# A change to a kernel

A Trainium2 kernel in Tile for eight cores. Each change is traced through the code before it is run; then its result is given, and at the end why.

## The inputs

From the reference program:

~~~python
D_MODEL = 1024
BATCH = 1
SEQ = 256
DEPTH = 2
GRID_W = 64
CTX_LEN = 256
N_MIXERS = 2
CHUNK = 128
D_FF = 2816
FFN_RES = 0.5
NORM_EPS = 1e-6
N_MOD = 9
M_HEADS = 8
M_DK = D_MODEL // 16
M_DV = D_MODEL // M_HEADS
M_QK = M_HEADS * M_DK
M_V = M_HEADS * M_DV
CONV_W = 5
M_IN = 2 * M_QK + 2 * M_V + 4 * M_HEADS
M_INIT = -1e30
R_HEADS = 4
R_DK = D_MODEL // R_HEADS
R_DV = 2 * R_DK
R_QK = R_HEADS * R_DK
R_V = R_HEADS * R_DV
R_IN = 2 * R_QK + 2 * R_V
ROPE_BASE = 10000.0
N_A = (DEPTH + 1) // 2
N_B = DEPTH // 2
kernel_name = "hybrid_mlstm_retention_macaron_dit"
F32 = jnp.float32
_drawn_inputs = setup_float32
def setup_float32(seed: int = 0) -> dict:
    key = jax.random.key(0)
    ks = jax.random.split(key, 20)
    nrm = lambda k, shape, s: jax.random.normal(k, shape, F32) * s
    x = nrm(ks[0], (BATCH, SEQ, D_MODEL), 1.0)
    c = nrm(ks[1], (BATCH, D_MODEL), 1.0)
    ctx = nrm(ks[2], (BATCH, CTX_LEN, D_MODEL), 1.0)
    c_ctx = nrm(ks[3], (D_MODEL,), 1.0)
    mod_w = nrm(ks[4], (DEPTH, D_MODEL, N_MOD * D_MODEL), 0.5 * D_MODEL ** -0.5)
    mod_b = nrm(ks[5], (DEPTH, N_MOD * D_MODEL), 0.01)
    norm_g = 1.0 + nrm(ks[6], (DEPTH, 3, D_MODEL), 0.01)
    ffn_w13 = nrm(ks[7], (DEPTH, 2, D_MODEL, 2 * D_FF), D_MODEL ** -0.5)
    ffn_w2 = nrm(ks[8], (DEPTH, 2, D_FF, D_MODEL), D_FF ** -0.5)
    m_w_in = nrm(ks[9], (N_A, D_MODEL, M_IN), D_MODEL ** -0.5)
    f_bias = jnp.linspace(3.0, 6.0, M_HEADS, dtype=F32)
    zero_h = jnp.zeros((M_HEADS,), F32)
    m_gate_b = jnp.concatenate([zero_h, f_bias, zero_h, f_bias]) + nrm(ks[10], (N_A, 4 * M_HEADS), 0.1)
    m_conv_w = nrm(ks[11], (N_A, CONV_W, 2 * M_QK), CONV_W ** -0.5)
    m_norm_g = 1.0 + nrm(ks[12], (N_A, M_V), 0.01)
    m_w_out = nrm(ks[13], (N_A, M_V, D_MODEL), M_V ** -0.5)
    r_w_in = nrm(ks[14], (N_B, D_MODEL, R_IN), D_MODEL ** -0.5)
    decay0 = jnp.log(jnp.exp2(5.0 + jnp.arange(R_HEADS, dtype=F32)) - 1.0)
    r_decay = decay0 + nrm(ks[15], (N_B, 2, R_HEADS), 0.05)
    r_norm_g = 1.0 + nrm(ks[16], (N_B, R_V), 0.01)
    r_w_out = nrm(ks[17], (N_B, R_V, D_MODEL), R_V ** -0.5)
    final_g = 1.0 + nrm(ks[18], (D_MODEL,), 0.01)
    return {"x": x, "c": c, "ctx": ctx, "c_ctx": c_ctx, "mod_w": mod_w, "mod_b": mod_b,
            "norm_g": norm_g, "ffn_w13": ffn_w13, "ffn_w2": ffn_w2, "m_w_in": m_w_in,
            "m_gate_b": m_gate_b, "m_conv_w": m_conv_w, "m_norm_g": m_norm_g, "m_w_out": m_w_out,
            "r_w_in": r_w_in, "r_decay": r_decay, "r_norm_g": r_norm_g, "r_w_out": r_w_out,
            "final_g": final_g}
def setup_float32(seed=0):
    import zlib
    import numpy as np
    out = dict(_drawn_inputs(seed))
    spreads = {}
    factors = {'mod_b': 3.616, 'norm_g': 8.0, 'm_norm_g': 8.0, 'r_norm_g': 8.0, 'final_g': 5.807}
    for name, (base, spread) in spreads.items():
        noise = np.random.default_rng([zlib.crc32(name.encode()), seed]).standard_normal(out[name].shape)
        drawn = base * np.exp(spread * noise) if base else spread * noise
        out[name] = __import__('jax').numpy.asarray(drawn.astype(out[name].dtype))
    for name, factor in factors.items():
        out[name] = (out[name] * factor).astype(out[name].dtype)
    return out
def setup_inputs():
    return {k: jnp.asarray(v).astype(jnp.bfloat16) for k, v in setup_float32(0).items()}
~~~

## The kernel

This version passes the check below. Parts that the changes do not touch are left out, as marked.

~~~python
import ml_dtypes
import numpy as np
from concourse import mybir, bass
BF = mybir.dt.bfloat16
F32 = mybir.dt.float32
I32 = mybir.dt.int32
ACT = mybir.ActivationFunctionType
ALU = mybir.AluOpType
G8 = [list(range(8))]
ALL = ("core_a", "core_b", "hbm")
EPS = 1e-6
NEG = -1e30
def input_shard_spec():
    return {
        "x": (None, ALL, None),
        "ctx": (None, ALL, None),
        "ffn_w2": (None, None, ALL, None),
        "m_norm_g": (None, ALL),
        "m_w_out": (None, ALL, None),
        "r_norm_g": (None, ALL),
        "r_w_out": (None, ALL, None),
        "r_decay": (None, None, ("core_a", "core_b")),
    }
def _tables():
    inv = 10000.0 ** (-np.arange(64, dtype=np.float64) / 64)
    t = np.arange(256)
    ang = np.concatenate([inv[:, None] * (t // 64)[None, :], inv[:, None] * (t % 64)[None, :]], axis=0)
    rope = np.stack([np.cos(ang), np.sin(ang)], axis=1).astype(np.float32)
    s = np.arange(128)
    fw = s[:, None] <= s[None, :]
    bw = s[:, None] >= s[None, :]
    eye = np.eye(128)
    con = np.stack([eye, fw, bw], axis=1)
    return rope, con.astype(ml_dtypes.bfloat16)
def kernel(tc, ins, outs):
    nc = tc.nc
# ... lines 37 to 42 left out
    pools = [
        tc.sbuf_pool(name="const", bufs=1),
        tc.sbuf_pool(name="wts", bufs=1),
        tc.sbuf_pool(name="act", bufs=2),
        tc.sbuf_pool(name="tmp", bufs=2),
        tc.psum_pool(name="ps", bufs=2),
    ]
    from contextlib import ExitStack
    with ExitStack() as st:
        cp, wp, ap, tp, pp = [st.enter_context(p) for p in pools]
        dma = nc.sync.dma_start
        def bank(name, n=512, dt=F32, tag="mm", bufs=None):
            if bufs is None:
                return pp.tile([128, n], dt, name=name, tag=tag, bufs=2)
            return pp.tile([128, n], dt, name=name, tag=tag, bufs=bufs)
        sc_raw = cp.tile([128, 2, 8], BF, name="sc_raw")
        nc.scalar.dma_start(out=sc_raw[:, 0, :], in_=ins["c"][0, :].rearrange("(p k) -> p k", k=8))
        nc.scalar.dma_start(out=sc_raw[:, 1, :], in_=ins["c_ctx"][:].rearrange("(p k) -> p k", k=8))
        con = cp.tile([128, 3, 128], BF, name="con")
        dec = cp.tile([128, 2], BF, name="dec")
        tok = cp.tile([64, 1024], BF, name="tok")
        mb6 = cp.tile([6, 384], BF, name="mb6")
        vecs = cp.tile([128, 128], BF, name="vecs")
# ... lines 66 to 70 left out
        def load_mod(l, j, gate):
            w = wp.tile([128, 8, 384], BF, name=f"modw{l}{j}", tag="modw", bufs=3)
            modw[l, j] = w
            gate(w[0:1, 0, 0:1])
            dma(out=w[:], in_=ins["mod_w"][l, :, :].rearrange("(p k) n -> p k n", k=8)[:, :, bass.ds(pid * 384 + 3072 * j, 384)])
        w13, w2 = {}, {}
        def load_w13(l, i, a, gate):
            if a == 0:
                w13[l, i] = wp.tile([128, 8, 2, 352], BF, name=f"w13_{l}{i}", tag="w13", bufs=2)
            w = w13[l, i]
            gate(w[0:1, 0, a, 0:1])
            dma(out=w[:, :, a, :], in_=ins["ffn_w13"][l, i, :, :].rearrange("(k p) (a c) -> p k a c", p=128, a=2)[:, :, a, bass.ds(pid * 352, 352)])
        def load_w2(l, i, gate):
            v = wp.tile([128, 3, 1024], BF, name=f"w2_{l}{i}", tag="w2", bufs=3)
            w2[l, i] = v
            gate(v[0:1, 0, 0:1])
            dma(out=v[:, 0:2, :], in_=ins["ffn_w2"][l, i, 0:256, :].rearrange("(m p) n -> p m n", p=128))
            dma(out=v[0:96, 2, :], in_=ins["ffn_w2"][l, i, 256:352, :])
        wi = ins["m_w_in"][0, :, :].rearrange("(k p) n -> p k n", p=128)
        wqk = wp.tile([128, 8, 128], BF, name="wqk")
        wvog = wp.tile([128, 8, 288], BF, name="wvog")
        gb = cp.tile([128, 4], BF, name="gb")
        cw = cp.tile([128, 5], BF, name="cw")
        mng = cp.tile([128, 1], BF, name="mng")
        wmo = wp.tile([128, 1024], BF, name="wmo")
        def load_qk(gate):
            gate(wqk[0:1, 0, 0:1])
            dma(out=wqk[:, :, 0:64], in_=wi[:, :, bass.ds(pid * 64, 64)])
            dma(out=wqk[:, :, 64:128], in_=wi[:, :, bass.ds(pid * 64 + 512, 64)])
            csrc = ins["m_conv_w"][0, :, :].rearrange("j n -> n j")
            dma(out=cw[0:64, :], in_=csrc[bass.ds(pid * 64, 64), :])
            dma(out=cw[64:128, :], in_=csrc[bass.ds(pid * 64 + 512, 64), :])
        def load_vog(gate):
            gate(wvog[0:1, 0, 0:1])
            dma(out=wvog[:, :, 0:128], in_=wi[:, :, bass.ds(pid * 128 + 1024, 128)])
            dma(out=wvog[:, :, 128:256], in_=wi[:, :, bass.ds(pid * 128 + 2048, 128)])
            dma(out=wvog[:, :, 256:288], in_=wi[:, :, 3072:3104])
            dma(out=gb[:], in_=ins["m_gate_b"][0, :].rearrange("(g h) -> g h", h=8)[:, bass.ds(pid, 1)].rearrange("g h -> (g h)").partition_broadcast(128))
            dma(out=mng[:], in_=ins["m_norm_g"][0, :].rearrange("(p o) -> p o", o=1))
            done.add("vog")
        rope = cp.tile([128, 2, 256], F32, name="rope")
        rng = cp.tile([128, 2], BF, name="rng")
        def load_mo(gate):
            gate(wmo[0:1, 0:1])
            dma(out=wmo[:], in_=ins["m_w_out"][0, :, :])
            dma(out=rng[:], in_=ins["r_norm_g"][0, :].rearrange("(e p) -> p e", p=128))
            dma(out=rope[:], in_=rope_d[:, :].rearrange("p (a b) -> p a b", a=2))
        ri = ins["r_w_in"][0, :, :].rearrange("(k p) n -> p k n", p=128)
        head, half = pid // 2, pid % 2
        wrqk = wp.tile([128, 8, 2, 256], BF, name="wrqk")
        wrv = wp.tile([128, 8, 768], BF, name="wrv")
        wro = wp.tile([128, 2, 1024], BF, name="wro")
        def load_rqk(i, gate):
            gate(wrqk[0:1, 0, i, 0:1])
            dma(out=wrqk[:, :, i, :], in_=ri[:, :, bass.ds(head * 256 + 1024 * i, 256)])
        def load_rv(i, gate):
            gate(wrv[0:1, 0, i * 256:i * 256 + 1])
            o = (pid * 256 + 2048, pid * 256 + 2304 - half * 512, pid * 256 + 4096)[i]
            dma(out=wrv[:, :, i * 256:i * 256 + 256], in_=ri[:, :, bass.ds(o, 256)])
        def load_ro(gate):
            gate(wro[0:1, 0, 0:1])
            dma(out=wro[:], in_=ins["r_w_out"][0, :, :].rearrange("(e p) n -> p e n", p=128))
# ... lines 133 to 143 left out
        def hook(n):
            for _ in range(min(n, len(pieces))):
                p = pieces.pop(0)
                p(lambda ap: nc.vector.memset(ap, 0.0))
                loaded.add((p.func.__name__,) + p.args if hasattr(p, "func") else (p.__name__,))
        def need(*key):
            while key not in loaded:
                hook(1)
# ... lines 152 to 157 left out
        ident = con[:, 0, :]
        conf = cp.tile([128, 3, 128], F32, name="conf")
        mask = cp.tile([128, 2, 128], F32, name="mask")
        ones_t = cp.tile([128, 128], F32, name="ones_t")
        nc.gpsimd.memset(ones_t[:], 1.0)
        nc.gpsimd.tensor_copy(conf[:], con[:])
        nc.gpsimd.tensor_scalar(mask[:], conf[:, 1:3, :], -1e30, 1e30, ALU.mult, ALU.add)
        ident_f, ones_f = conf[:, 0, :], ones_t[:]
        tri = (conf[:, 1, :], conf[:, 2, :])
        neg = cp.tile([128, 3, 128], F32, name="neg")
        nc.gpsimd.tensor_scalar(neg[:, 0:2, :], conf[:, 1:3, :], -1.0, None, ALU.mult)
        nc.gpsimd.memset(neg[:, 2, :], -1.0)
        onesm = cp.tile([128, 128], BF, name="onesm")
        nc.vector.memset(onesm[:], 1.0 / 1024)
        vt = cp.tile([128, 74], F32, name="vt")
        ng = lambda l, j: vt[:, (l * 3 + j) * 8:(l * 3 + j) * 8 + 8]
        fing = vt[:, 48:56]
        modb = vt[:, 56:74]
        sc = cp.tile([128, 2, 8], BF, name="sc")
        def sigmoid(o, e, i):
            nc.scalar.activation(e, i, ACT.Exp, scale=-1.0)
            nc.vector.tensor_scalar(e, e, 1e38, 1.0, ALU.min, ALU.add)
            nc.vector.reciprocal(o, e)
        xT = {}
        def start():
            tp_ps = bank("tp_ps", 512, BF)
            for ch in range(8):
                nc.tensor.transpose(tp_ps[:, ch * 64:(ch + 1) * 64], tok[:, ch * 128:(ch + 1) * 128], ident[0:64, 0:64])
            tpv = tp_ps[:].rearrange("p (c t) -> p c t", c=8)
            scf = cp.tile([128, 2, 8], F32, name="scf")
            sigmoid(scf[:], scf[:], sc_raw[:])
            nc.vector.tensor_tensor(sc[:], scf[:], sc_raw[:], ALU.mult)
            for s, o in (("c", 32), ("x", 0)):
                t = ap.tile([128, 8, 32], F32, name=f"res_{s}", tag=f"res_{s}")
                nc.vector.tensor_copy(t[:], tpv[:, :, o:o + 32])
                xT[s] = t
                sqs[s] = square(t, s, "in" + s)
            vt_ps = bank("vt_ps", 128, BF, tag="misc")
            for m in range(3):
                nc.tensor.transpose(vt_ps[:, m * 6:m * 6 + 6], mb6[:, m * 128:(m + 1) * 128], ident[0:6, 0:6])
            nc.vector.tensor_copy(vt[:, 56:74].rearrange("p (a m) -> p m a", m=3), vt_ps[:, 0:18].rearrange("p (m a) -> p m a", m=3))
            nc.tensor.transpose(vt_ps[:, 32:88], vecs[0:56, :], ident[0:56, 0:56])
            nc.vector.tensor_copy(vt[:, 0:56], vt_ps[:, 32:88])
        def allgather(dst, src, stream):
            with tc.collective(replica_groups=G8, shared_outs=[dst[:]], sems=1, stream=stream) as cc:
                (sem,) = cc.sems
                inc = cc.remote_dma_broadcast_einops(dst[:], src[:], remote_sem=sem, repeat="R p f -> S p R f")
                cc.wait_inc(sem, inc, acquire=[dst[:]])
        def alltoall(dst, src, stream):
            with tc.collective(replica_groups=G8, shared_outs=[dst[:]], sems=1, stream=stream) as cc:
                (sem,) = cc.sems
                inc = cc.remote_dma_broadcast_einops(dst[:], src[:], remote_sem=sem, rearrange="R p S f -> S p R f")
                cc.wait_inc(sem, inc, acquire=[dst[:]])
        mods = {}
        def modulation(l, js):
            n = len(js)
            ps = bank(f"mod_ps{l}{js[0]}", 18, tag="misc")
            for a, j in enumerate(js):
                for m in range(3):
                    o = (a * 3 + m) * 2
                    for k in range(8):
                        nc.tensor.matmul(ps[:, o:o + 2], lhsT=modw[l, j][:, k, m * 128:(m + 1) * 128], rhs=sc[:, :, k], start=(k == 0), stop=(k == 7))
            mine = ap.tile([128, n * 6], F32, name=f"mod_mine{l}{js[0]}", tag="modmine")
            b = modb[:, l * 9 + 3 * js[0]:l * 9 + 3 * js[0] + 3 * n]
            nc.vector.tensor_tensor(
                mine[:].rearrange("p (m s) -> p m s", s=2), ps[:, 0:6 * n].rearrange("p (m s) -> p m s", s=2),
                b.unsqueeze(2).to_broadcast([128, 3 * n, 2]), ALU.add)
            full = cp.tile([128, 8, n * 6], F32, name=f"mod{l}{js[0]}")
            allgather(full, mine, "m")
            if l == 0 and js[0] == 0:
                hook(1)
            yield 0.65 * n, 3.0, 0
            for a, j in enumerate(js):
                if n > 1:
                    fl = cp.tile([128, 24, 2], F32, name=f"modc{l}{j}")
                    nc.vector.tensor_copy(fl[:].rearrange("p (r m) s -> p r (m s)", m=3), full[:, :, a * 6:a * 6 + 6])
                    fv = fl[:]
                else:
                    fv = full[:].rearrange("p r (m s) -> p (r m) s", s=2)
                for si, s in ((1, "c"), (0, "x")):
                    if l == 1 and j == 2 and s == "c":
                        continue
                    v = lambda m: fv[:, m * 8:(m + 1) * 8, si]
                    gs = cp.tile([128, 8], F32, name=f"gs{l}{j}{s}")
                    nc.vector.scalar_tensor_tensor(gs[:], v(1), 1.0, ng(l, j), ALU.add, ALU.mult)
                    gt = cp.tile([128, 8], F32, name=f"gt{l}{j}{s}")
                    nc.gpsimd.tensor_scalar(gt[:], v(2), 1.0 if j == 1 else 0.5, None, ALU.mult)
                    mods[l, j, s] = (gs, v(0), gt)
        bc = lambda v: v.unsqueeze(2).to_broadcast([128, 8, 32])
        def rsqrt(o, i, n, nm):
            v = tp.tile([128, 32], F32, name=f"rv_{nm}", tag="rsq_v")[:, 0:n]
            t = tp.tile([128, 32], F32, name=f"rt_{nm}", tag="rsq_t")[:, 0:n]
            nc.vector.tensor_scalar(v, i, EPS, None, ALU.add)
            nc.vector.tensor_scalar(t.bitcast(I32), v.bitcast(I32), 1, None, ALU.logical_shift_right)
            nc.vector.tensor_scalar(o.bitcast(I32), t.bitcast(I32), -1.0, float(0x5F3759DF), ALU.mult, ALU.add)
            for _ in range(2):
                nc.vector.scalar_tensor_tensor(t, o, -0.5, o, ALU.mult, ALU.mult)
                nc.vector.tensor_tensor(t, t, v, ALU.mult)
                nc.vector.scalar_tensor_tensor(o, t, 1.5, o, ALU.add, ALU.mult)
        def square(x, s, nm):
            sq = tp.tile([128, 8, 32], BF, name=f"sq_{nm}", tag=f"sq_{s}")
            nc.scalar.activation(sq[:], x[:], ACT.Square)
            return sq
        def rms(sq, s, nm):
            ps = bank(f"ss_{nm}", 32, tag="misc")
            for ch in range(8):
                nc.tensor.matmul(ps[:, :], lhsT=onesm[:], rhs=sq[:, ch, :], start=(ch == 0), stop=(ch == 7))
            r = tp.tile([128, 32], F32, name=f"r_{nm}", tag=f"r_{s}")
            rsqrt(r[:], ps[:, :], 32, nm)
            return r
        sqs = {}
        def norm_gather(l, j, s):
            nm = f"n{l}{j}{s}"
            early = (l, j, s) not in mods
            if early:
                r = rms(sqs[s], s, nm)
                yield 0.25, 1.0, 1
            while (l, j, s) not in mods:
                yield 0, 0.5, 1
            gs, sh, _ = mods[l, j, s]
            x = xT[s]
            xg = tp.tile([128, 8, 32], F32, name=f"xg_{nm}", tag=f"xg_{s}")
            nc.vector.tensor_tensor(xg[:], x[:], bc(gs[:]), ALU.mult)
            if not early:
                r = rms(sqs[s], s, nm)
            nc.vector.tensor_tensor(xg[:], xg[:], r[:].unsqueeze(1).to_broadcast([128, 8, 32]), ALU.mult)
            h = ap.tile([128, 256], BF, name=f"h_{nm}", tag=f"h_{s}")
            nc.vector.tensor_tensor(h[:].rearrange("p (t c) -> p c t", c=8), xg[:], bc(sh), ALU.add)
            hT = ap.tile([128, 8, 256], BF, name=f"hT_{nm}", tag=f"hT_{s}", bufs=1)
            allgather(hT, h, s)
            yield 0.25, 6.0, 0
            return hT
        def feat(hT, k):
            return hT[:].rearrange("p r (t c) -> p (r t) c", c=8)[:, :, k]
        def project_out(nm, s, gate, ktiles, lhs, rhs):
            src = ap.tile([128, 8, 256], BF, name=f"src_{nm}", tag=f"src_{s}", bufs=1)
            for c2 in range(4):
                ps = bank(f"dn_{nm}_{c2}", tag="dn")
                for a in range(2):
                    ch = c2 * 2 + a
                    for k, kp in enumerate(ktiles):
                        nc.tensor.matmul(ps[:, a * 256:(a + 1) * 256], lhsT=lhs(k, kp, ch), rhs=rhs(k, kp), start=(k == 0), stop=(k == len(ktiles) - 1))
                o = src[:, :, c2 * 64:(c2 + 1) * 64].rearrange("p s (a t) -> p a s t", a=2)
                i = ps[:].rearrange("p (a s t) -> p a s t", a=2, s=8)
                if c2 % 2 == 0:
                    for a in range(2):
                        nc.scalar.activation(o[:, a], i[:, a], ACT.Copy, scale=gate[:, c2 * 2 + a:c2 * 2 + a + 1])
                else:
                    g = gate[:, c2 * 2:c2 * 2 + 2].unsqueeze(2).unsqueeze(3).to_broadcast([128, 2, 8, 32])
                    nc.vector.tensor_tensor(o, i, g, ALU.mult)
                if c2 < 3:
                    yield 0.27 * len(ktiles), 0, 0
            rec = ap.tile([128, 8, 256], BF, name=f"rec_{nm}", tag=f"hT_{s}", bufs=1)
            alltoall(rec, src, s)
            yield 0.27 * len(ktiles), 4.2, 1
            ps = bank(f"sum_{nm}", 256, tag="misc")
            for r in range(8):
                nc.tensor.matmul(ps[:, :], lhsT=ident, rhs=rec[:, r, :], start=(r == 0), stop=(r == 7))
            t = ap.tile([128, 8, 32], F32, name=f"res_{nm}", tag=f"res_{s}")
            nc.vector.tensor_tensor(t[:], xT[s][:], ps[:, :].rearrange("p (c t) -> p c t", c=8), ALU.add)
            hook(1)
            xT[s] = t
            sqs[s] = square(t, s, nm)
            yield 1.05, 0.9, 1
        MT = (128, 128, 96)
        def ffn(l, j, i, s):
            nm = f"f{l}{i}{s}"
            hT = yield from norm_gather(l, j, s)
            if (l, i, s) == (0, 0, "x"):
                hook(4)
            need("load_w2", l, i)
            w, v = w13[l, i], w2[l, i]
            hid = ap.tile([128, 3, 256], BF, name=f"hid_{nm}", tag=f"hid_{s}")
            for mt, mp in enumerate(MT):
                ps = bank(f"up_{nm}_{mt}")
                for a in range(2):
                    for k in range(8):
                        nc.tensor.matmul(
                            ps[0:mp, a * 256:(a + 1) * 256],
                            lhsT=w[:, k, a, mt * 128:mt * 128 + mp], rhs=feat(hT, k), start=(k == 0), stop=(k == 7))
                sl = tp.tile([128, 256], F32, name=f"sl_{nm}_{mt}", tag="sl")
                nc.scalar.activation(sl[0:mp, :], ps[0:mp, 0:256], ACT.Silu)
                nc.vector.tensor_tensor(hid[0:mp, mt, :], sl[0:mp, :], ps[0:mp, 256:512], ALU.mult)
                if mt == 1 and s == "x":
                    hook(1)
                yield 2.1, (0 if mt < 2 else 0.6), 0
            yield from project_out(nm, s, mods[l, j, s][2], MT,
                        lambda k, kp, ch: v[0:kp, k, ch * 128:(ch + 1) * 128], lambda k, kp: hid[0:kp, k, :])
        cwf = cp.tile([128, 5], F32, name="cwf")
        dg = cp.tile([128, 5, 128], BF, name="dg")
        mngf = cp.tile([128, 1], F32, name="mngf")
        def mlstm_consts():
            nc.vector.tensor_copy(cwf[:], cw[:])
            for j in range(5):
                nc.vector.tensor_scalar(dg[:, j, :], ident, cwf[:, j:j + 1], None, ALU.mult)
            nc.vector.tensor_copy(mngf[:], mng[:])
        vaug = cp.tile([128, 4, 130], BF, name="vaug")
        nc.gpsimd.memset(vaug[:], 1.0)
        negr = cp.tile([128, 256], F32, name="negr")
        nc.gpsimd.memset(negr[:], NEG)
        qk = {s: cp.tile([64, 2, 256], BF, name=f"qk_{s}") for s in "cx"}
        raw = {s: cp.tile([128, 260], BF, name=f"raw_{s}") for s in "cx"}
        for s in "cx":
            nc.gpsimd.memset(raw[s][:], 0.0)
        lf = {s: cp.tile([128, 2, 2], F32, name=f"lf_{s}") for s in "cx"}
        ucol = {s: cp.tile([128, 2, 2], F32, name=f"ucol_{s}") for s in "cx"}
        uctx = cp.tile([128, 2, 2], F32, name="uctx")
        minit = cp.tile([128, 2], F32, name="minit")
        done = set()
        def mlstm(s):
            si = 0 if s == "c" else 1
            nm = f"m{s}"
            if s == "c":
                while "vog" not in done:
                    yield 0, 0.5, 0
                mlstm_consts()
            hT = yield from norm_gather(0, 1, s)
            hook(1)
            vps = pp.tile([128, 2, 512], F32, name=f"vog_{nm}", tag="big", bufs=1)
            for b in range(2):
                for k in range(8):
                    nc.tensor.matmul(vps[:, b, 0:288], lhsT=feat(hT, k)[:, b * 128:(b + 1) * 128], rhs=wvog[:, k, :], start=(k == 0), stop=(k == 7))
                yield 1.3, 0, 0
            gt = ap.tile([128, 2, 4], F32, name=f"gt_{nm}", tag="gt")
            gsel = vps[:, :, 256:288].rearrange("p b (g h) -> p b g h", h=8)[:, :, :, bass.ds(pidv, 1)].rearrange("p b g o -> p b (g o)")
            nc.vector.tensor_tensor(gt[:], gsel, gb[:].unsqueeze(1).to_broadcast([128, 2, 4]), ALU.add)
            fg = gt[:, :, 1::2].rearrange("p b d -> p d b")
            ig = gt[:, :, 0::2].rearrange("p b d -> p d b")
            e = tp.tile([128, 2, 2], F32, name=f"e_{nm}", tag="e")
            nc.scalar.activation(e[:], fg, ACT.Abs)
            nc.scalar.activation(e[:], e[:], ACT.Exp, scale=-1.0)
            nc.scalar.activation(e[:], e[:], ACT.Ln, bias=1.0)
            nc.vector.scalar_tensor_tensor(lf[s][:], fg, 0.0, e[:], ALU.min, ALU.subtract)
            nc.vector.tensor_copy(vaug[:, 2 * si:2 * si + 2, 0:128], vps[:, :, 0:128])
            so = ap.tile([128, 2, 128], F32, name=f"so_{nm}", tag="so")
            ps = bank(f"qk_{nm}")
            for k in range(8):
                nc.tensor.matmul(ps[:, 0:256], lhsT=wqk[:, k, :], rhs=feat(hT, k), start=(k == 0), stop=(k == 7))
            nc.vector.tensor_copy(raw[s][:, 2:258], ps[:, 0:256])
            sigmoid(so[:], so[:], vps[:, :, 128:256])
            yield 1.05, 0.4, 0
            ups = bank(f"u_{nm}")
# ... lines 400 to 407 left out
            M = ap.tile([128, 2, 256], F32, name=f"M_{nm}", tag="M")
# ... lines 409 to 419 left out
            bcol = tp.tile([128, 6], F32, name=f"bcol_{nm}", tag="bcol")
# ... lines 421 to 423 left out
            md = tp.tile([128, 2, 2, 128], F32, name=f"md_{nm}", tag="md")
# ... lines 425 to 434 left out
            sg = tp.tile([64, 512], F32, name=f"sgm_{nm}", tag="sgm", bufs=1)
# ... lines 436 to 442 left out
            cl = tp.tile([128, 2, 2], F32, name=f"cl_{nm}", tag="cl")
            nc.vector.tensor_tensor(cl[:], mcp[:, :].rearrange("p (d b) -> p d b", d=2), bc4, ALU.add)
            P = {}
            keys = [("c", 0), ("c", 1)] + ([("x", 0), ("x", 1)] if si else [])
            Ws = {}
            for key in keys:
                ks, kk = key
                W = tp.tile([128, 2, 256], F32, name=f"W_{nm}_{ks}{kk}", tag=f"W{ks}{kk}", bufs=1)
# ... lines 451 to 462 left out
            for key in keys:
                ks, kk = key
                W = Ws[key]
                sps = bank(f"S_{nm}_{ks}{kk}", 256)
                nc.tensor.matmul(sps[:, :], lhsT=qk[ks][:, 1, kk * 128:(kk + 1) * 128], rhs=qk[s][:, 0, :], start=True, stop=True)
                Pt = ap.tile([128, 2, 256], BF, name=f"P_{nm}_{ks}{kk}", tag=f"P{ks}{kk}", bufs=1)
# ... lines 469 to 478 left out
            nps = pp.tile([128, 2, 512], F32, name=f"num_{nm}", tag="big", bufs=1)
# ... lines 480 to 483 left out
                        nc.tensor.matmul(nps[:, b, d * 256:d * 256 + 129], lhsT=P[q][:, d, b * 128:(b + 1) * 128], rhs=vaug[:, 2 * "cx".index(q[0]) + q[1], 0:129], start=(n == 0), stop=(n == len(ks) - 1))
            nv = nps[:].rearrange("p b (d e) -> p b d e", d=2)
            clv = cl[:].rearrange("p d b -> p b d")
            rd = tp.tile([128, 2, 2], F32, name=f"rd_{nm}", tag="rd")
# ... lines 488 to 490 left out
            hs = tp.tile([128, 2, 128], F32, name=f"hs_{nm}", tag="hs")
            st6 = tp.tile([128, 2, 6], F32, name=f"st_{nm}", tag="st6")
            mvr = tp.tile([128, 2, 2], F32, name=f"mv_{nm}", tag="mvr")
            rs = tp.tile([128, 2], F32, name=f"rs_{nm}", tag="rs")
            y = tp.tile([128, 2, 128], BF, name=f"y_{nm}", tag="ym")
            for b in range(2):
                nc.scalar.activation(hs[:, b, :], nv[:, b, 0, 0:128], ACT.Copy, scale=rd[:, b, 0:1])
            for b in range(2):
                nc.vector.scalar_tensor_tensor(hs[:, b, :], nv[:, b, 1, 0:128], rd[:, b, 1:2], hs[:, b, :], ALU.mult, ALU.add)
            for b in range(2):
                nc.vector.bn_stats(st6[:, b, :], hs[:, b, :])
            for b in range(2):
                nc.vector.bn_aggr(mvr[:, b, :], st6[:, b, :])
            nc.vector.tensor_scalar(rs[:], mvr[:, :, 1], EPS, None, ALU.add)
            nc.scalar.activation(rs[:], rs[:], ACT.Ln)
            nc.scalar.activation(rs[:], rs[:], ACT.Exp, scale=-0.5)
            for b in range(2):
                nc.vector.scalar_tensor_tensor(hs[:, b, :], hs[:, b, :], mvr[:, b, 0:1], so[:, b, :], ALU.subtract, ALU.mult)
            for b in range(2):
                nc.vector.tensor_scalar(y[:, b, :], hs[:, b, :], rs[:, b:b + 1], None, ALU.mult)
            yield 0.8, 4.0, 0
            yT = ap.tile([128, 256], BF, name=f"yT_{nm}", tag="yT")
            tps = bank(f"yt_{nm}", 256, BF, tag="misc")
            for b in range(2):
                nc.tensor.transpose(tps[:, b * 128:(b + 1) * 128], y[:, b, :], ident)
            nc.scalar.activation(yT[:], tps[:, :], ACT.Copy, scale=mngf[:, 0:1])
            hook(1)
            yield 0.2, 0.5, 0
            yield from project_out(nm, s, mods[0, 1, s][2], (128,),
                        lambda k, kp, ch: wmo[:, ch * 128:(ch + 1) * 128], lambda k, kp: yT[:, :])
        def head_norm(full, own, gate, n, nm):
            st6 = tp.tile([128, 6], F32, name=f"st_{nm}", tag="st6")
            nc.vector.bn_stats(st6[:], full)
            mvr = tp.tile([128, 2], F32, name=f"mv_{nm}", tag="mvr")
            nc.vector.bn_aggr(mvr[:], st6[:])
            rs = tp.tile([128, 1], F32, name=f"rs_{nm}", tag="rs")
            rsqrt(rs[:], mvr[:, 1:2], 1, nm)
            yn = tp.tile([128, 256], F32, name=f"yn_{nm}", tag="yn")
            nc.vector.tensor_scalar(yn[:, 0:n], own, mvr[:, 0:1], rs[:, 0:1], ALU.subtract, ALU.mult)
            y = tp.tile([128, 256], BF, name=f"y_{nm}", tag="y")
            nc.vector.tensor_tensor(y[:, 0:n], yn[:, 0:n], gate, ALU.mult)
            return y
        rngf = cp.tile([128, 2], F32, name="rngf")
        vr = cp.tile([128, 4, 512], BF, name="vr")
        krT = cp.tile([128, 2, 512], BF, name="krT")
        D = cp.tile([128, 4, 256], F32, name="D")
        lg = cp.tile([128, 2], F32, name="lg")
        decf = cp.tile([128, 2], F32, name="decf")
        def decay(lo, hi):
            if lo == 0:
                nc.vector.tensor_copy(decf[:], dec[:])
                nc.scalar.activation(lg[:], decf[:], ACT.Abs)
                nc.scalar.activation(lg[:], lg[:], ACT.Exp, scale=-1.0)
                nc.scalar.activation(lg[:], lg[:], ACT.Ln, bias=1.0)
                nc.vector.scalar_tensor_tensor(lg[:], decf[:], 0.0, lg[:], ALU.min, ALU.subtract)
            kw = dict(allow_small_or_imprecise_dtypes=True)
            for kb in range(lo, hi):
                terms = []
                for n in range(2):
                    t = tp.tile([128, 256], F32, name=f"dist{n}_{kb}", tag="dist")
                    base = (256 - 128 * kb) if n == 0 else (256 + 128 * kb if kb < 2 else 128 * (kb - 2))
                    sg = 1 if n == 0 else -1
                    nc.gpsimd.iota(t[:], pattern=[[sg, 256]], base=base, channel_multiplier=-sg, **kw)
                    o = tp.tile([128, 256], F32, name=f"decay{n}_{kb}", tag="decay")
                    nc.vector.tensor_scalar(o[:], t[:], 0.0, None, ALU.max)
                    nc.scalar.activation(o[:], o[:], ACT.Exp, scale=lg[:, n:n + 1])
                    nc.vector.scalar_tensor_tensor(o[:], t[:], 0.0, o[:], ALU.is_ge, ALU.mult)
                    terms.append(o)
                nc.vector.scalar_tensor_tensor(terms[0][:], terms[0][:], 1.0, terms[1][:], ALU.mult, ALU.add)
                nc.vector.tensor_scalar(D[:, kb, :], terms[0][:], 0.0625, None, ALU.mult)
        def rqk(hT, i, nm):
            ps = bank(nm)
            for a in range(2):
                for k in range(8):
                    nc.tensor.matmul(ps[:, a * 256:(a + 1) * 256], lhsT=wrqk[:, k, i, a::2], rhs=feat(hT, k), start=(k == 0), stop=(k == 7))
            return ps
        def rope_to(dst_e, dst_o, ps, nm):
            pv = ps[:].rearrange("p (a t) -> p a t", a=2)
            mc = tp.tile([128, 2, 256], BF, name=f"mc_{nm}", tag="mc")
            ms = tp.tile([128, 2, 256], BF, name=f"ms_{nm}", tag="ms")
            nc.vector.tensor_tensor(mc[:], pv, rope[:, 0:1, :].to_broadcast([128, 2, 256]), ALU.mult)
            nc.vector.tensor_tensor(ms[:], pv, rope[:, 1:2, :].to_broadcast([128, 2, 256]), ALU.mult)
            nc.vector.tensor_tensor(dst_e, mc[:, 0, :], ms[:, 1, :], ALU.subtract)
            nc.vector.tensor_tensor(dst_o, ms[:, 0, :], mc[:, 1, :], ALU.add)
        def rv(hT, si):
            for b in range(2):
                ps = bank(f"rv{si}{b}")
                for k in range(8):
                    nc.tensor.matmul(ps[:, :], lhsT=feat(hT, k)[:, b * 128:(b + 1) * 128], rhs=wrv[:, k, 0:512], start=(k == 0), stop=(k == 7))
                if b == 0:
                    nc.scalar.activation(vr[:, 2 * si + b, :], ps[:, :], ACT.Copy)
                else:
                    nc.vector.tensor_copy(vr[:, 2 * si + b, :], ps[:, :])
                yield 2.1, 0, 0
        def retention_ctx():
            hT = yield from norm_gather(1, 1, "c")
            need("load_rv", 1)
            ps = rqk(hT, 1, "rk_c")
            nc.scalar.activation(krT[:, :, 0:256], ps[:].rearrange("p (a t) -> p a t", a=2), ACT.Copy)
            yield 2.1, 0, 0
            yield from rv(hT, 0)
            done.add("rc")
        def retention_x():
            need("load_ro")
            nc.vector.tensor_copy(rngf[:], rng[:])
            hT = yield from norm_gather(1, 1, "x")
            qrT = ap.tile([128, 2, 256], BF, name="qrT", bufs=1)
            psq = rqk(hT, 0, "rq_x")
            rope_to(qrT[:, 0, :], qrT[:, 1, :], psq, "q")
            yield 2.1, 0, 0
            psk = rqk(hT, 1, "rk_x")
            rope_to(krT[:, 0, 256:512], krT[:, 1, 256:512], psk, "k")
            yield 2.1, 0, 0
            yield from rv(hT, 1)
            sg = ap.tile([128, 2, 256], F32, name="sg", bufs=1)
            for b in range(2):
                ps = bank(f"rg{b}")
                for k in range(8):
                    nc.tensor.matmul(ps[:, 0:256], lhsT=feat(hT, k)[:, b * 128:(b + 1) * 128], rhs=wrv[:, k, 512:768], start=(k == 0), stop=(k == 7))
                nc.scalar.activation(sg[:, b, :], ps[:, 0:256], ACT.Silu)
                yield 1.05, 0, 0
            while "rc" not in done:
                yield 0, 0.5, 0
            Pt = ap.tile([128, 4, 256], BF, name="Pr", bufs=1)
            for kb in range(4):
                ps = bank(f"rS{kb}", 256, tag="dn")
                for a in range(2):
                    nc.tensor.matmul(ps[:, :], lhsT=krT[:, a, kb * 128:(kb + 1) * 128], rhs=qrT[:, a, :], start=(a == 0), stop=(a == 1))
                nc.vector.tensor_tensor(Pt[:, kb, :], ps[:, :], D[:, kb, :], ALU.mult)
                yield 0.27, 0.2, 0
            yT = ap.tile([128, 2, 256], BF, name="ryT", bufs=1)
            for b in range(2):
                ps = bank(f"ro{b}")
                for kb in range(4):
                    nc.tensor.matmul(ps[:, :], lhsT=Pt[:, kb, b * 128:(b + 1) * 128], rhs=vr[:, kb, :], start=(kb == 0), stop=(kb == 3))
                yield 1.05, 0, 0
                y = head_norm(ps[:, :], ps[:, 0:256], sg[:, b, :], 256, f"r{b}")
                tps = bank(f"ryt{b}", 256, BF, tag="misc")
                for e in range(2):
                    nc.tensor.transpose(tps[:, e * 128:(e + 1) * 128], y[:, e * 128:(e + 1) * 128], ident)
                for e in range(2):
                    nc.scalar.activation(yT[:, e, b * 128:(b + 1) * 128], tps[:, e * 128:(e + 1) * 128], ACT.Copy, scale=rngf[:, e:e + 1])
            yield from project_out("rx", "x", mods[1, 1, "x"][2], (128, 128),
                        lambda k, kp, ch: wro[:, k, ch * 128:(ch + 1) * 128], lambda k, kp: yT[:, k, :])
        def stream_c():
            yield from ffn(0, 0, 0, "c")
            yield from mlstm("c")
            yield from ffn(0, 2, 1, "c")
            yield from ffn(1, 0, 0, "c")
            yield from retention_ctx()
        def stream_x():
            yield from ffn(0, 0, 0, "x")
            yield from mlstm("x")
            yield from ffn(0, 2, 1, "x")
            yield from ffn(1, 0, 0, "x")
            yield from retention_x()
            yield from ffn(1, 2, 1, "x")
        def stream_m():
            decay(0, 1)
            yield from modulation(0, [0])
            yield 0, 3.0, 0
            decay(1, 4)
            while not modw.get((0, 2)):
                yield 0, 1.0, 0
            yield 0, 9.0, 0
            yield from modulation(0, [1, 2])
            while not modw.get((1, 2)):
                yield 0, 1.0, 0
            yield 0, 12.0, 0
            yield from modulation(1, [0, 1, 2])
        def mark(k):
            done.add(k)
        def run(streams):
            now, last = 0.0, None
            ready = {g: (0.1 * n, 0) for n, g in enumerate(streams)}
            while ready:
                able = [g for g in ready if ready[g][0] <= now]
                if able:
                    g = min(able, key=lambda q: (-ready[q][1], q is not last, ready[q][0]))
                else:
                    g = min(ready, key=lambda q: ready[q][0])
                now = max(now, ready[g][0])
                try:
                    cost, lat, urgent = next(g)
                except StopIteration:
                    del ready[g]
                    continue
                now += cost
                ready[g] = (now + lat, urgent)
                if cost > 0.5:
                    last = g
        E = mybir.EngineType
        with tc.manual_schedule(engines={E.PE, E.Activation, E.DVE, E.SP}):
            start()
            run([stream_c(), stream_x(), stream_m()])
        x = xT["x"]
        r = rms(sqs["x"], "x", "fin")
        xg = tp.tile([128, 8, 32], F32, name="xg_fin", tag="xg_x")
        nc.vector.tensor_tensor(xg[:], x[:], bc(fing), ALU.mult)
        hf = ap.tile([128, 8, 32], BF, name="hf")
        nc.vector.tensor_tensor(hf[:], xg[:], r[:].unsqueeze(1).to_broadcast([128, 8, 32]), ALU.mult)
        fps = bank("fps", 256, BF, tag="mm")
        for ch in range(8):
            g, e = ch // 2, ch % 2
            nc.tensor.transpose(fps[32 * g:32 * g + 32, e * 128:(e + 1) * 128], hf[:, ch, :], ident, tile_position=(0, 32 * g))
        om = ap.tile([128, 256], BF, name="om", tag="h_x")
        nc.vector.tensor_copy(om[:], fps[:, :])
        every = ap.tile([128, 8, 256], BF, name="every", tag="hT_x", bufs=1)
# ... lines 699 to 702 left out
~~~

## The check

Each version is built for the chip and then run in the instruction-level simulator with its race detector on. The run must end, and the outputs must be finite and agree with the reference within bounds. A version can fail by a data race, a semaphore race, a deadlock, NaN or inf, wrong values, a read of memory that it has not written, or a refusal by the build. The simulator fills memory that was never written with NaN and refuses most reads of bytes that still belong to an earlier tile. Tile gives a tile its slot at its first write; tiles of one tag take their slots in the order in which the code first writes them, while other ready work may be reordered; a deadlock over slots is found when the kernel is built.

## Change 1, to the kernel above

~~~diff
--- before.py
+++ after.py
@@ -51,6 +51,9 @@
     with ExitStack() as st:
         cp, wp, ap, tp, pp = [st.enter_context(p) for p in pools]
         dma = nc.sync.dma_start
+        def table(i):
+            nc.scalar.add_instruction(mybir.InstLoadActFuncSet(
+                name=nc.get_next_instruction_name(), engine=mybir.EngineType.Activation, act_func_set_id=i))
         def bank(name, n=512, dt=F32, tag="mm", bufs=None):
             if bufs is None:
                 return pp.tile([128, n], dt, name=name, tag=tag, bufs=2)
@@ -180,13 +183,14 @@
             nc.vector.reciprocal(o, e)
         xT = {}
         def start():
+            table(6)
+            scf = cp.tile([128, 2, 8], F32, name="scf")
+            sigmoid(scf[:], scf[:], sc_raw[:])
+            nc.vector.tensor_tensor(sc[:], scf[:], sc_raw[:], ALU.mult)
             tp_ps = bank("tp_ps", 512, BF)
             for ch in range(8):
                 nc.tensor.transpose(tp_ps[:, ch * 64:(ch + 1) * 64], tok[:, ch * 128:(ch + 1) * 128], ident[0:64, 0:64])
             tpv = tp_ps[:].rearrange("p (c t) -> p c t", c=8)
-            scf = cp.tile([128, 2, 8], F32, name="scf")
-            sigmoid(scf[:], scf[:], sc_raw[:])
-            nc.vector.tensor_tensor(sc[:], scf[:], sc_raw[:], ALU.mult)
             for s, o in (("c", 32), ("x", 0)):
                 t = ap.tile([128, 8, 32], F32, name=f"res_{s}", tag=f"res_{s}")
                 nc.vector.tensor_copy(t[:], tpv[:, :, o:o + 32])
@@ -196,8 +200,16 @@
             for m in range(3):
                 nc.tensor.transpose(vt_ps[:, m * 6:m * 6 + 6], mb6[:, m * 128:(m + 1) * 128], ident[0:6, 0:6])
             nc.vector.tensor_copy(vt[:, 56:74].rearrange("p (a m) -> p m a", m=3), vt_ps[:, 0:18].rearrange("p (m a) -> p m a", m=3))
+            for s in "cx":
+                rr[s] = rms(sqs[s], s, "in" + s)
+            decay(0, 0)
             nc.tensor.transpose(vt_ps[:, 32:88], vecs[0:56, :], ident[0:56, 0:56])
+            g = modulation(0, [0])
+            next(g)
             nc.vector.tensor_copy(vt[:, 0:56], vt_ps[:, 32:88])
+            decay(0, 1)
+            for _ in g:
+                pass
         def allgather(dst, src, stream):
             with tc.collective(replica_groups=G8, shared_outs=[dst[:]], sems=1, stream=stream) as cc:
                 (sem,) = cc.sems
@@ -265,21 +277,16 @@
             r = tp.tile([128, 32], F32, name=f"r_{nm}", tag=f"r_{s}")
             rsqrt(r[:], ps[:, :], 32, nm)
             return r
-        sqs = {}
+        sqs, rr = {}, {}
         def norm_gather(l, j, s):
             nm = f"n{l}{j}{s}"
-            early = (l, j, s) not in mods
-            if early:
-                r = rms(sqs[s], s, nm)
-                yield 0.25, 1.0, 1
             while (l, j, s) not in mods:
                 yield 0, 0.5, 1
             gs, sh, _ = mods[l, j, s]
             x = xT[s]
             xg = tp.tile([128, 8, 32], F32, name=f"xg_{nm}", tag=f"xg_{s}")
             nc.vector.tensor_tensor(xg[:], x[:], bc(gs[:]), ALU.mult)
-            if not early:
-                r = rms(sqs[s], s, nm)
+            r = rr.pop(s, None) or rms(sqs[s], s, nm)
             nc.vector.tensor_tensor(xg[:], xg[:], r[:].unsqueeze(1).to_broadcast([128, 8, 32]), ALU.mult)
             h = ap.tile([128, 256], BF, name=f"h_{nm}", tag=f"h_{s}")
             nc.vector.tensor_tensor(h[:].rearrange("p (t c) -> p c t", c=8), xg[:], bc(sh), ALU.add)
@@ -293,9 +300,11 @@
             src = ap.tile([128, 8, 256], BF, name=f"src_{nm}", tag=f"src_{s}", bufs=1)
             for c2 in range(4):
                 ps = bank(f"dn_{nm}_{c2}", tag="dn")
-                for a in range(2):
-                    ch = c2 * 2 + a
-                    for k, kp in enumerate(ktiles):
+                order = [(a, k) for a in range(2) for k in range(len(ktiles))]
+                if c2 == 0:
+                    order.sort(key=lambda q: q[1] == len(ktiles) - 1)
+                for a, k in order:
+                        ch, kp = c2 * 2 + a, ktiles[k]
                         nc.tensor.matmul(ps[:, a * 256:(a + 1) * 256], lhsT=lhs(k, kp, ch), rhs=rhs(k, kp), start=(k == 0), stop=(k == len(ktiles) - 1))
                 o = src[:, :, c2 * 64:(c2 + 1) * 64].rearrange("p s (a t) -> p a s t", a=2)
                 i = ps[:].rearrange("p (a s t) -> p a s t", a=2, s=8)
@@ -327,6 +336,7 @@
                 hook(4)
             need("load_w2", l, i)
             w, v = w13[l, i], w2[l, i]
+            table(18)
             hid = ap.tile([128, 3, 256], BF, name=f"hid_{nm}", tag=f"hid_{s}")
             for mt, mp in enumerate(MT):
                 ps = bank(f"up_{nm}_{mt}")
@@ -340,7 +350,7 @@
                 nc.vector.tensor_tensor(hid[0:mp, mt, :], sl[0:mp, :], ps[0:mp, 256:512], ALU.mult)
                 if mt == 1 and s == "x":
                     hook(1)
-                yield 2.1, (0 if mt < 2 else 0.6), 0
+                yield 2.1, 0, 0
             yield from project_out(nm, s, mods[l, j, s][2], MT,
                         lambda k, kp, ch: v[0:kp, k, ch * 128:(ch + 1) * 128], lambda k, kp: hid[0:kp, k, :])
         cwf = cp.tile([128, 5], F32, name="cwf")
@@ -372,6 +382,7 @@
                     yield 0, 0.5, 0
                 mlstm_consts()
             hT = yield from norm_gather(0, 1, s)
+            table(6)
             hook(1)
             vps = pp.tile([128, 2, 512], F32, name=f"vog_{nm}", tag="big", bufs=1)
             for b in range(2):
@@ -518,18 +529,6 @@
             yield 0.2, 0.5, 0
             yield from project_out(nm, s, mods[0, 1, s][2], (128,),
                         lambda k, kp, ch: wmo[:, ch * 128:(ch + 1) * 128], lambda k, kp: yT[:, :])
-        def head_norm(full, own, gate, n, nm):
-            st6 = tp.tile([128, 6], F32, name=f"st_{nm}", tag="st6")
-            nc.vector.bn_stats(st6[:], full)
-            mvr = tp.tile([128, 2], F32, name=f"mv_{nm}", tag="mvr")
-            nc.vector.bn_aggr(mvr[:], st6[:])
-            rs = tp.tile([128, 1], F32, name=f"rs_{nm}", tag="rs")
-            rsqrt(rs[:], mvr[:, 1:2], 1, nm)
-            yn = tp.tile([128, 256], F32, name=f"yn_{nm}", tag="yn")
-            nc.vector.tensor_scalar(yn[:, 0:n], own, mvr[:, 0:1], rs[:, 0:1], ALU.subtract, ALU.mult)
-            y = tp.tile([128, 256], BF, name=f"y_{nm}", tag="y")
-            nc.vector.tensor_tensor(y[:, 0:n], yn[:, 0:n], gate, ALU.mult)
-            return y
         rngf = cp.tile([128, 2], F32, name="rngf")
         vr = cp.tile([128, 4, 512], BF, name="vr")
         krT = cp.tile([128, 2, 512], BF, name="krT")
@@ -537,7 +536,7 @@
         lg = cp.tile([128, 2], F32, name="lg")
         decf = cp.tile([128, 2], F32, name="decf")
         def decay(lo, hi):
-            if lo == 0:
+            if hi == 0:
                 nc.vector.tensor_copy(decf[:], dec[:])
                 nc.scalar.activation(lg[:], decf[:], ACT.Abs)
                 nc.scalar.activation(lg[:], lg[:], ACT.Exp, scale=-1.0)
@@ -619,17 +618,33 @@
                 nc.vector.tensor_tensor(Pt[:, kb, :], ps[:, :], D[:, kb, :], ALU.mult)
                 yield 0.27, 0.2, 0
             yT = ap.tile([128, 2, 256], BF, name="ryT", bufs=1)
-            for b in range(2):
-                ps = bank(f"ro{b}")
+            ops = pp.tile([128, 2, 512], F32, name="ro", tag="big", bufs=1)
+            st6 = tp.tile([128, 2, 6], F32, name="st_r", tag="st6")
+            mvr = tp.tile([128, 2, 2], F32, name="mv_r", tag="mvr")
+            rs = tp.tile([128, 2], F32, name="rs_r", tag="rs")
+            yn = tp.tile([128, 2, 256], F32, name="yn_r", tag="md", bufs=1)
+            y = tp.tile([128, 2, 256], BF, name="y_r", tag="y")
+            table(6)
+            for b in range(2):
                 for kb in range(4):
-                    nc.tensor.matmul(ps[:, :], lhsT=Pt[:, kb, b * 128:(b + 1) * 128], rhs=vr[:, kb, :], start=(kb == 0), stop=(kb == 3))
+                    nc.tensor.matmul(ops[:, b, :], lhsT=Pt[:, kb, b * 128:(b + 1) * 128], rhs=vr[:, kb, :], start=(kb == 0), stop=(kb == 3))
                 yield 1.05, 0, 0
-                y = head_norm(ps[:, :], ps[:, 0:256], sg[:, b, :], 256, f"r{b}")
+                nc.vector.bn_stats(st6[:, b, :], ops[:, b, :])
+                nc.vector.bn_aggr(mvr[:, b, :], st6[:, b, :])
+                nc.vector.tensor_scalar(rs[:, b:b + 1], mvr[:, b, 1:2], EPS, None, ALU.add)
+                nc.scalar.activation(rs[:, b:b + 1], rs[:, b:b + 1], ACT.Ln)
+                nc.scalar.activation(rs[:, b:b + 1], rs[:, b:b + 1], ACT.Exp, scale=-0.5)
+                nc.vector.scalar_tensor_tensor(yn[:, b, :], ops[:, b, 0:256], mvr[:, b, 0:1], sg[:, b, :], ALU.subtract, ALU.mult)
+            for b in range(2):
+                nc.vector.tensor_scalar(y[:, b, :], yn[:, b, :], rs[:, b:b + 1], None, ALU.mult)
                 tps = bank(f"ryt{b}", 256, BF, tag="misc")
                 for e in range(2):
-                    nc.tensor.transpose(tps[:, e * 128:(e + 1) * 128], y[:, e * 128:(e + 1) * 128], ident)
+                    nc.tensor.transpose(tps[:, e * 128:(e + 1) * 128], y[:, b, e * 128:(e + 1) * 128], ident)
                 for e in range(2):
-                    nc.scalar.activation(yT[:, e, b * 128:(b + 1) * 128], tps[:, e * 128:(e + 1) * 128], ACT.Copy, scale=rngf[:, e:e + 1])
+                    if e == 0:
+                        nc.scalar.activation(yT[:, e, b * 128:(b + 1) * 128], tps[:, e * 128:(e + 1) * 128], ACT.Copy, scale=rngf[:, e:e + 1])
+                    else:
+                        nc.vector.tensor_scalar(yT[:, e, b * 128:(b + 1) * 128], tps[:, e * 128:(e + 1) * 128], rngf[:, e:e + 1], None, ALU.mult)
             yield from project_out("rx", "x", mods[1, 1, "x"][2], (128, 128),
                         lambda k, kp, ch: wro[:, k, ch * 128:(ch + 1) * 128], lambda k, kp: yT[:, k, :])
         def stream_c():
@@ -646,10 +661,10 @@
             yield from retention_x()
             yield from ffn(1, 2, 1, "x")
         def stream_m():
-            decay(0, 1)
-            yield from modulation(0, [0])
-            yield 0, 3.0, 0
+            yield 0, 7.0, 0
+            table(6)
             decay(1, 4)
+            table(18)
             while not modw.get((0, 2)):
                 yield 0, 1.0, 0
             yield 0, 9.0, 0
@@ -663,6 +678,7 @@
         def run(streams):
             now, last = 0.0, None
             ready = {g: (0.1 * n, 0) for n, g in enumerate(streams)}
+            start()
             while ready:
                 able = [g for g in ready if ready[g][0] <= now]
                 if able:
@@ -681,7 +697,6 @@
                     last = g
         E = mybir.EngineType
         with tc.manual_schedule(engines={E.PE, E.Activation, E.DVE, E.SP}):
-            start()
             run([stream_c(), stream_x(), stream_m()])
         x = xT["x"]
         r = rms(sqs["x"], "x", "fin")
~~~

### Trace

1. The diff in order.
- `table(i)`: adds an activation-table load on the scalar queue; no buffer.
- `start()`: `scf`/`sc` move ahead of the transposes.
- `start()` tail: `rms` for c and x, `decay(0, 0)`, then `modulation(0, [0])` around the second `vt` copy and `decay(0, 1)`. PSUM tag "misc", tiles `r_c`, `r_x`, `lg`, `D`.
- `norm_gather`: the early path goes; `rr.pop(s, None) or rms(...)`.
- `project_out`: matmul order for `c2 == 0` in a "dn" bank.
- `ffn`: `table(18)`; last latency 0. `mlstm`: `table(6)`.
- `head_norm` removed; `decay` tests `hi == 0`.
- `retention_x`: `ops` in tag "big", `yn` in "md", `st6`, `mvr`, `rs`, `y`; a DVE evacuation for `e == 1`.
- `stream_m` loses decay 0 and modulation 0; `run` calls `start()`.

2. `table`. Do loads of sets 6 and 18 leave an ACTIVATE without its function when the streams interleave, for example a Silu after another stream's `table(6)`? The Trainium skill's ScalarE page says that a missing function gives a wrong result without a fault, and that a back-end pass normally places a load before each activation needing one. The passing version mixes Exp, Ln and Silu with no explicit load, so it rests on that placement. The printed lines do not show what each id holds; no fault follows from them.

3. `sc`. `sigmoid(scf[:], scf[:], sc_raw[:])` reads bytes filled by the two `nc.scalar.dma_start` lines; `scf` is written by the Exp first. `sc` is complete before modulation's `rhs=sc[:, :, k]`. Closed.

4. Tag "misc" has 2 slots. Could the longer life of `vt_ps` starve the others? First writes: `vt_ps` takes one slot; `ss_inc` the second. `ss_inx` comes while `vt_ps` still awaits its `vecs` transpose. `ss_inc` is last read by the first `tensor_scalar` of `rsqrt`, earlier on DVE than any use of `ss_inx`; its slot returns to the free pool. `ss_inx` takes it, and after its own `rsqrt` read `mod_ps00` takes it. The PE order is `ss_inc`, `ss_inx`, `vecs` transpose, modulation matmuls; the DVE order is the two `rsqrt`, the `decf` copy, `lg`, the `mine` addition, the `vt` copy. No edge leads back. With slots handed out from a free pool this completes; strict rotation would put `ss_inx` on the slot of `vt_ps` and block, but allocation is from a free pool.

5. Are `vt` fields present when read? `mine` reads `modb`, that is `vt[:, 56:74]`, copied before the `rms` calls. `ng(0, 0)` reads `vt[:, 0:8]`, and its copy stands before `for _ in g: pass`. The generator yields once, after the allgather, so that loop finishes `mods[0, 0, s]`. Ordered.

6. `decay`. `decay(0, 0)` writes `lg` and runs no loop trips; `decay(0, 1)` does kb 0; `decay(1, 4)` does 1, 2, 3. All four `D` blocks are written before `Pt` reads them. `lg` precedes every Exp that uses it.

7. `norm_gather`. For the first call per stream `rr.pop` returns the tile from `start`; later pops return None and `rms` runs on the newest `sqs[s]`. First use of x: `sqs["x"]` is still the square of the input, so `r` matches `xT`. Removing the early branch leaves only the wait for `mods`, which `stream_m` still fills; the hooks that load `modw[0, 2]` remain in place.

8. `project_out`, three k-tiles (`MT`), `c2 = 0`. `order` starts as (0,0),(0,1),(0,2),(1,0),(1,1),(1,2). The key `q[1] == 2` is False for k 0 and 1, so a stable sort gives (0,0),(0,1),(1,0),(1,1),(0,2),(1,2).
`ps` is `bank(...)`, 512 fp32 = 2048 bytes, one bank; a=0 uses columns 0-255, a=1 columns 256-511. All matmuls write 128 partitions, so four quadrants.

9. Do the two groups disturb each other? The flags by hand:
- (0,0), start True: bits of the whole bank cleared, columns 0-255 overwritten and set.
- (0,1): bits set, adds; columns 0-255 hold k0 + k1.
- (1,0), start True: the Trainium skill's PSUM page says that the first matmul of a group clears the written bits over the whole 2 KiB bank on the quadrants written, not only its own columns. Bits of columns 0-255 are now clear, data kept.
- (1,1): adds on columns 256-511.
- (0,2), start False: bits of columns 0-255 clear, so it overwrites. k0 + k1 are lost.
- (1,2): adds; a=1 is right.
So ch 0 holds only the 96-row tile of 352 rows. No later line adds the lost 256 rows: the evacuation `nc.scalar.activation(o[:, a], i[:, a], ACT.Copy, ...)` reads the bank as it is.

10. Other shapes. mLSTM has one k-tile: both keys True, order (0,0),(1,0), each group complete, harmless. Retention has two: (0,0),(1,0),(0,1),(1,1), so (0,1) overwrites and half of ch 0 is lost there too. For `c2` 1 to 3 the order is the old one.

11. Size. Every ffn call on every core drops 256 of its 352 hidden rows for features 0-127. `norm_g` is scaled by 8, so the hidden values are large and the ffn term is not small beside the residual. The error passes through the all-to-all into `xT` and every later norm. Values stay finite.

12. `retention_x`. `ops` spans two banks, one per b, groups in sequence, each bank's start clearing only itself. `yn` is 2 × 256 × 4 = 2048 bytes per partition, equal to `md`; `md` has the pool's 2 buffers while `yn` asks 1, and what the builder makes of that mix is not printed. `scalar_tensor_tensor` takes one PSUM tensor, `ops`, with `sg` in SBUF, legal. `rs` columns and `y` are written before their reads.

13. Forecast: the overwrite of step 9 occurs on every schedule, since PE order is fixed, and raises no error. The slot turn of step 4 and the mixed buffer count of step 12 are only possibilities. Finite wrong outputs are expected first.

Verdict before the run: it gives wrong values (chance of passing: 5 in 100).

### Result

The version was refused by the build.

~~~text
AssertionError: In a pool, same tags must have the same bufs, align_bytes and offset, but bufs 1 != 2 or align_bytes 32 != 32 or offset None != None for md
~~~

## Trying a fix

The message says that tiles of one tag in a pool must agree on bufs, and that 1 != 2 for md; align_bytes and offset agree. In pool tmp, opened with bufs=2, mlstm makes md under tag "md" without bufs, hence 2. The change's yn in retention_x asks bufs=1 on that tag. Step 12 raised this without deciding it. A repair that keeps `yn` on that tag has to give both one count. Dropping bufs=1 from yn keeps the two slots of md and adds none. The other tags that retention_x joins, big, st6, mvr and rs, agree in count. The refusal came before any value was computed, so the overwrite of step 9 still stands in this version. It needs one clear per bank: start only at a == 0, k == 0, which keeps the new matmul order.

~~~diff
--- before.py
+++ after.py
@@ -306,5 +306,5 @@
                 for a, k in order:
                         ch, kp = c2 * 2 + a, ktiles[k]
-                        nc.tensor.matmul(ps[:, a * 256:(a + 1) * 256], lhsT=lhs(k, kp, ch), rhs=rhs(k, kp), start=(k == 0), stop=(k == len(ktiles) - 1))
+                        nc.tensor.matmul(ps[:, a * 256:(a + 1) * 256], lhsT=lhs(k, kp, ch), rhs=rhs(k, kp), start=(a == 0 and k == 0), stop=(k == len(ktiles) - 1))
                 o = src[:, :, c2 * 64:(c2 + 1) * 64].rearrange("p s (a t) -> p a s t", a=2)
                 i = ps[:].rearrange("p (a s t) -> p a s t", a=2, s=8)
@@ -623,5 +623,5 @@
             mvr = tp.tile([128, 2, 2], F32, name="mv_r", tag="mvr")
             rs = tp.tile([128, 2], F32, name="rs_r", tag="rs")
-            yn = tp.tile([128, 2, 256], F32, name="yn_r", tag="md", bufs=1)
+            yn = tp.tile([128, 2, 256], F32, name="yn_r", tag="md")
             y = tp.tile([128, 2, 256], BF, name="y_r", tag="y")
             table(6)
~~~

Both md tiles now have two buffers of 2048 bytes, so no space is added. The start at (0, 0) clears the whole bank; (1, 0) then finds clear bits at columns 256-511 and overwrites, and every later k adds, for one, two or three k-tiles. PE keeps that order. The remaining risks are the misc slots in start, the explicit table loads, and a second half that relies on the bank-wide clear. They weigh less than the two cured faults. Chance of passing: 77 in 100.

The patched version stopped with an error in the simulator.

~~~text
concourse.bass_interp.WorkerFailure: Worker process crashed during simulation: 1 (exit code 1), 2 (exit code 1), 3 (exit code 1), 4 (exit code 1), 5 (exit code 1), 6 (exit code 1), 7 (exit code 1), 8 (exit code 1)
Worker 1 raised RuntimeError: I-412: start=False matmul into dn_f00c_0_406 outside an open accumulation group in that PSUM bank (none started, already stopped, or the data belongs to another group): missing start=True?
(The other workers' errors are in this exception's `raised`, and on stderr.)
~~~

### A second try, on top of the first

The md refusal is gone. The second edit of the first try fell short: dn_f00c_0 is the c2 == 0 bank of project_out, and I-412 refuses a start=False matmul there outside an open group. Under start=(a == 0 and k == 0), a == 1 never starts a group. The order is (0,0), (0,1), (1,0), (1,1), (0,2), (1,2). So (1,0) enters columns that no group started, and (1,2) comes after the stop of (0,2). Restoring start=(k == 0) alone brings back the lost sums of step 9. Two interleaved groups need a bank each here, if each keeps a start and stop of its own. For c2 == 0, a second tile of tag dn gives a == 1 that bank and keeps the deferred last k-tile. The Copy evacuation must read each half from its tile.

~~~diff
--- before.py
+++ after.py
@@ -301,4 +301,5 @@
             for c2 in range(4):
                 ps = bank(f"dn_{nm}_{c2}", tag="dn")
+                halves = (ps, bank(f"dn_{nm}_b", tag="dn") if c2 == 0 else ps)
                 order = [(a, k) for a in range(2) for k in range(len(ktiles))]
                 if c2 == 0:
@@ -306,10 +307,10 @@
                 for a, k in order:
                         ch, kp = c2 * 2 + a, ktiles[k]
-                        nc.tensor.matmul(ps[:, a * 256:(a + 1) * 256], lhsT=lhs(k, kp, ch), rhs=rhs(k, kp), start=(a == 0 and k == 0), stop=(k == len(ktiles) - 1))
+                        nc.tensor.matmul(halves[a][:, a * 256:(a + 1) * 256], lhsT=lhs(k, kp, ch), rhs=rhs(k, kp), start=(k == 0), stop=(k == len(ktiles) - 1))
                 o = src[:, :, c2 * 64:(c2 + 1) * 64].rearrange("p s (a t) -> p a s t", a=2)
                 i = ps[:].rearrange("p (a s t) -> p a s t", a=2, s=8)
                 if c2 % 2 == 0:
                     for a in range(2):
-                        nc.scalar.activation(o[:, a], i[:, a], ACT.Copy, scale=gate[:, c2 * 2 + a:c2 * 2 + a + 1])
+                        nc.scalar.activation(o[:, a], halves[a][:].rearrange("p (a s t) -> p a s t", a=2, s=8)[:, a], ACT.Copy, scale=gate[:, c2 * 2 + a:c2 * 2 + a + 1])
                 else:
                     g = gate[:, c2 * 2:c2 * 2 + 2].unsqueeze(2).unsqueeze(3).to_broadcast([128, 2, 8, 32])
~~~

Each half of c2 == 0 now has its own bank, start and stop, so neither group clears or closes the other. For c2 1 to 3 both halves share one bank one after the other, as in the passing version. Tag dn keeps two slots: c2 == 0 takes both, and every earlier holder is evacuated in code before the next yield, so no cycle is seen. A fault after the first project_out, which the simulator had not reached, remains possible. Chance of passing: 86 in 100.

The patched version passed the check.

The run confirms that the build accepts `md` and that I-412 is gone, with no new fault on the whole path; the patched version was not run on a chip. The patch cures both faults and keeps the deferred k-tile. It gives up the free second `dn` slot during `c2 == 0`, needlessly with one k-tile. "It needs one clear per bank" in the first try names one scheme as the only one, and the passing patch shows another. By the rule of the written bits, one clear gives right sums on a chip, because the second half uses disjoint columns whose bits are clear. It is the simulator's group rule that refused it in the first try, with a `stop` on each half. "Two interleaved groups need a bank each" in the second try rests on its condition, that each keeps a start and stop of its own.

## Why change 1 failed

The deciding rule comes from the builder's message: within a pool, all tiles of one tag must agree in `bufs`, `align_bytes` and `offset`, and a count left out is the pool's own. Before the change only `mlstm` used this tag in the printed lines, and `head_norm` kept its scratch under the tag `yn`. Size plays no part: both shapes take 2048 bytes per partition.

The refusal hid a second fault, the one that step 9 found. A `start` clears the written bits of its whole bank on the quadrants written, so a group that another group's `start` interrupts loses its partial sum. The first try's run adds the simulator's own rule: a `start=False` matmul, as this kernel writes it, must fall in an open group of that bank, so one shared clear with a `stop` on each half is refused here as well. Before the change each half finished its group before the next began, which met both rules. The interleaving of step 9 with its original flags was not run.

On a chip. The build refuses this version, so no program exists and nothing reaches a chip.

The trace in hindsight. Step 12 reached the place and stopped. It wrote that "`md` has the pool's 2 buffers while `yn` asks 1, and what the builder makes of that mix is not printed", and step 13 then ranked it among "only possibilities". Tiles of one tag share one set of slots, and one set cannot have two counts. Where a tag has an explicit count, the printed kernel repeats it at each use, as `bufs=1` on every `hT_` and `big` tile. A refusal while building also precedes any wrong value, so the ranking was reversed.

Steps 8 to 10 describe a separate fault of the failing version, and by the Trainium skill's page on PSUM their reasoning holds. No run showed the wrong values: the first try had already changed the flags, and the simulator stopped it on the group rule. Step 13's "raises no error" holds for a chip but was not supported for the simulator: I-412 also lists data that "belongs to another group", so the original flags may have met a refusal there and not finite wrong outputs.

To carry over. When a change puts a new tile under an existing tag, compare its `bufs`, `align_bytes` and `offset` with those of every other tile of the tag in that pool, counting the pool's `bufs` where none is written, before ranking any fault that needs a run. When it interleaves two accumulation groups, check that no `start` of one comes while the other is unfinished in the same bank and quadrant. A bank for each group meets this rule and the simulator's group rule as well.
